# A change to a kernel

A Trainium2 kernel in Tile. Each change is traced through the code before it is run; then its result is given, and at the end why.

## The inputs

From the reference program:

~~~python
D_MODEL = 1024
BATCH = 1
SEQ = 2048
DEPTH = 1
N_MIXERS = 2
N_MEM = 256
MIX_WIDTH = D_MODEL
MEM_HEADS = 4
MEM_WIDTH = MIX_WIDTH // 4
MEM_HEAD_DIM = MEM_WIDTH // MEM_HEADS
MAIN_WIDTH = MIX_WIDTH - MEM_WIDTH
MLA_HEADS = 12
QK_NOPE = 64
QK_ROPE = 32
V_HEAD = MAIN_WIDTH // MLA_HEADS
Q_LORA = (3 * D_MODEL) // 8
KV_LORA = D_MODEL // 4
ROPE_THETA = 10000.0
Q_BLOCK = 128
FNET_GROUPS = 4
FNET_GROUP_DIM = MAIN_WIDTH // FNET_GROUPS
EPS = 1e-6
MLA_IN = Q_LORA + KV_LORA + QK_ROPE + MEM_WIDTH + MIX_WIDTH
FNET_IN = MAIN_WIDTH + MEM_WIDTH + MIX_WIDTH
kernel_name = "hybrid_mla_fnet_memory_encoder"
_drawn_inputs = setup_inputs
def setup_inputs(seed: int = 0) -> dict:
    key = jax.random.key(seed)
    ks = jax.random.split(key, 24)
    f32 = jnp.float32
    def w(k, shape, fan_in):
        return jax.random.normal(k, shape, f32) * (fan_in ** -0.5)
    def gain(k, n):
        return 1.0 + 0.02 * jax.random.normal(k, (n,), f32)
    x = jax.random.normal(ks[0], (BATCH, SEQ, D_MODEL), f32)
    mem = jax.random.normal(ks[1], (BATCH, N_MEM, D_MODEL), f32)
    offsets = jax.random.randint(ks[2], (BATCH, 1), 0, 1024, dtype=jnp.int32)
    positions = (jnp.arange(SEQ, dtype=jnp.int32)[None, :] + offsets).astype(jnp.int32)
    return {
        "x": x,
        "mem": mem,
        "positions": positions,
        "norm_g_l0": gain(ks[3], D_MODEL),
        "w_in_l0": w(ks[4], (D_MODEL, MLA_IN), D_MODEL),
        "q_norm_g_l0": gain(ks[5], Q_LORA),
        "kv_norm_g_l0": gain(ks[6], KV_LORA),
        "w_uq_l0": w(ks[7], (Q_LORA, MLA_HEADS * (QK_NOPE + QK_ROPE)), Q_LORA),
        "w_ukv_l0": w(ks[8], (KV_LORA, MLA_HEADS * (QK_NOPE + V_HEAD)), KV_LORA),
        "mem_norm_g_l0": gain(ks[9], D_MODEL),
        "w_mem_kv_l0": w(ks[10], (D_MODEL, 2 * MEM_WIDTH), D_MODEL),
        "w_out_l0": w(ks[11], (MIX_WIDTH, D_MODEL), MIX_WIDTH),
        "norm_g_l1": gain(ks[12], D_MODEL),
        "w_in_l1": w(ks[13], (D_MODEL, FNET_IN), D_MODEL),
        "w_fnet_l1": w(ks[14], (FNET_GROUPS, FNET_GROUP_DIM, FNET_GROUP_DIM), FNET_GROUP_DIM),
        "mem_norm_g_l1": gain(ks[15], D_MODEL),
        "w_mem_kv_l1": w(ks[16], (D_MODEL, 2 * MEM_WIDTH), D_MODEL),
        "w_out_l1": w(ks[17], (MIX_WIDTH, D_MODEL), MIX_WIDTH),
        "final_norm_g": gain(ks[18], D_MODEL),
    }
def setup_inputs(seed=0):
    import zlib
    import numpy as np
    out = dict(_drawn_inputs(seed))
    spreads = {}
    factors = {'norm_g_l0': 8.0,
     'q_norm_g_l0': 8.0,
     'kv_norm_g_l0': 8.0,
     'mem_norm_g_l0': 8.0,
     'final_norm_g': 2.903}
    for name, (base, spread) in spreads.items():
        noise = np.random.default_rng([zlib.crc32(name.encode()), seed]).standard_normal(out[name].shape)
        drawn = base * np.exp(spread * noise) if base else spread * noise
        out[name] = __import__('jax').numpy.asarray(drawn.astype(out[name].dtype))
    for name, factor in factors.items():
        out[name] = (out[name] * factor).astype(out[name].dtype)
    return out
~~~

## The kernel

This version passes the check below. Parts that the changes do not touch are left out, as marked.

~~~python
from contextlib import ExitStack
import concourse.bass as bass
import concourse.tile as tile
from concourse import mybir
from concourse.masks import make_identity
from concourse._compat import with_exitstack
F16 = mybir.dt.float16
F32 = mybir.dt.float32
BF16 = mybir.dt.bfloat16
I32 = mybir.dt.int32
AF = mybir.ActivationFunctionType
ALU = mybir.AluOpType
AX = mybir.AxisListType
PSUM = bass.MemoryType.PSUM
P = 128
SEQ = 2048
DM = 1024
NT = SEQ // P
NK = DM // P
# ... lines 20 to 23 left out
ROPE = 32
QKD = NOPE + ROPE
VD = 64
MHEADS = 4
QL = 384
# ... lines 29 to 35 stand in the diff
CH = 512
NCH = SEQ // CH
TPC = CH // P
WS = 64.0
IWS = 1.0 / WS
XS = 16.0
XW = 1.0 / (XS * WS)
BS = 1.0 / 16.0
# ... lines 44 to 57 left out
def kernel_body(ctx: ExitStack, tc: tile.TileContext, a, out: bass.AP):
# ... lines 59 to 62 left out
    w_in = a["w_in_l0"]
    sb = ctx.enter_context(tc.tile_pool(name="sb", bufs=1))
    ps = ctx.enter_context(tc.tile_pool(name="ps", bufs=1, space=PSUM))
    pin = [False]
# ... lines 67 to 77 left out
    vec, act, gps = Ordered(nc.vector), Ordered(nc.scalar), Ordered(nc.gpsimd)
    dram = ctx.enter_context(tc.tile_pool(name="dram", bufs=1, space=bass.MemoryType.DRAM))
    TAGS = {"B": 29, "V": 4, "W1": 9, "cn": 4, "st": 4, "sm": 2,
            "sc": 3, "m": 3, "pv": 2}
    cnt = [0]
    def T(tag, shape, dt):
        cnt[0] += 1
        return sb.tile(shape, dt, tag=tag, bufs=TAGS[tag], name=f"{tag}_{cnt[0]}")
    def PT(tag):
        cnt[0] += 1
        return ps.tile([P, 512], F32, tag=tag, bufs=TAGS[tag], name=f"ps_{tag}_{cnt[0]}")
    strict = [False]
    def mm(o, lhsT, rhs, start, stop):
        ins = nc.tensor.matmul(o, lhsT, rhs, start=start, stop=stop, skip_group_check=True)
        if strict[0]:
            tc.keep_in_program_order(ins)
        return ins
    def transpose(o, i):
        ins = nc.tensor.transpose(o, i, ident)
        if strict[0]:
            tc.keep_in_program_order(ins)
    def stt(o, i0, s, i1, op0, op1):
        vec.scalar_tensor_tensor(out=o, in0=i0, scalar=s, in1=i1, op0=op0, op1=op1)
    def tsc(o, i, s1, s2, op0, op1):
        vec.tensor_scalar(out=o, in0=i, scalar1=s1, scalar2=s2, op0=op0, op1=op1)
    def acopy(o, i, scale=1.0):
        act.activation(o, i, AF.Copy, scale=scale)
    def evac_hilo(hi, lo, p, scale=1.0):
# ... lines 106 to 120 left out
    cqT = sb.tile([P, 2, 3, SEQ], F16, tag="cq", bufs=1, name="cqT")
    ckvT = sb.tile([P, 2, 2, SEQ], F16, tag="ckv", bufs=1, name="ckvT")
    def load(o, i):
        tc.keep_in_program_order(nc.sync.dma_start(o, i))
# ... lines 125 to 132 left out
        vec.tensor_tensor(r, r, t, op=ALU.mult)
    def rms_rows(src, junk, n, scale=1.0):
        st = T("st", [P, 4], F32)
        act.activation(junk, src, AF.Square, scale=scale, accum_out=st[:, 0:1])
# ... lines 137 to 142 left out
        vec.tensor_scalar(out=xn, in0=xn, scalar1=r, scalar2=None, op0=ALU.mult)
        return hT
    def row_T(xn, hT, scale=1.0):
        for hf in range(2):
            pt = PT("m")
# ... lines 148 to 152 left out
    def split_w(hi, lo, src, s=WS):
        acopy(hi, src, s)
        stt(lo, src, s, hi, ALU.mult, ALU.subtract)
    def rope(t1, t2, c, s, pa, pb, pc):
        gps.tensor_tensor(pa, t1, c, op=ALU.mult)
        gps.tensor_tensor(pb, t2, s, op=ALU.mult)
        gps.tensor_tensor(pc, t1, s, op=ALU.mult)
        gps.tensor_tensor(t1, pa, pb, op=ALU.subtract)
        gps.tensor_tensor(pa, t2, c, op=ALU.mult)
        gps.tensor_tensor(t2, pa, pc, op=ALU.add)
    gcol = sb.tile([P, 2 * NK], F32, name="gcol")
    nc.sync.dma_start(gcol, a["gcols"])
    junk = sb.tile([P, QL], BF16, name="junk")
    raws = {}
    W1r = {}
    def load_xT(t):
        raws[t] = T("B", [P, DM], F32)
# ... lines 170 to 186 stand in the diff
    load(gc[:, QL:QL + KVL], a["kv_norm_g_l0"].partition_broadcast(P))
# ... lines 188 to 195 stand in the diff
        xs = T("V", [P, DM], F32)
        load(xs, x[t * P:(t + 1) * P, :])
        r = rms_rows(xs, xs, DM)
        gps.tensor_scalar(out=rt[:, t, 0:1], in0=r, scalar1=XW, scalar2=None, op0=ALU.mult)
    def make_tables():
# ... lines 201 to 210 left out
        vec.tensor_scalar(out=kf, in0=kf, scalar1=-MAGIC, scalar2=None, op0=ALU.add)
# ... lines 212 to 215 left out
        stt(kf, angf, -1.0, angf, ALU.mult, ALU.max)
        tsc(kf, kf, -1.0, PI / 2.0, ALU.mult, ALU.add)
        act.activation(ctab.rearrange("p t f -> p (t f)"), kf, AF.Sin)
    ops = {}
    def hilo(dst, src, eng):
# ... lines 221 to 232 stand in the diff
            gps.tensor_tensor(out, i0, i1, op=op)
        def two(name, src, eng):
# ... lines 235 to 243 stand in the diff
            w = T("B", [P, 2, DM], F16)
            hilo((w[:, 0], w[:, 1]), x0, vec)
            o["A11"] = (w[:, 0, 0:H], w[:, 1, 0:H])
            o["A12"] = (w[:, 0, H:DM], w[:, 1, H:DM])
            hs.extend((x0[:, 0:H], x0[:, H:DM], x1[:, 0:H], x1[:, H:DM]))
# ... lines 249 to 260 left out
    def prod_mm(ps_, i, an, wn, start, stop, blk, cols=None, js=range(4), fill=None):
        hi, lo = ops[i][an]
        for j in js:
# ... lines 264 to 266 left out
            wh, wl = blk(wn, j, 0), blk(wn, j, 1)
            if cols is None:
                o = ps_[:, 0:wh.shape[-1]]
            else:
                o, wh, wl = ps_[:, cols], wh[:, cols], wl[:, cols]
            mm(o, lo[:, js_], wh, start and j == 0, False)
# ... lines 273 to 371 stand in the diff
        khi, klo = krT
        evac_hilo(khi[NOPE:QKD, sl], klo[NOPE:QKD, sl], p2[0:ROPE, 2 * P:3 * P])
    kmem = [None]
    vmem = [None]
    wms = {}
# ... lines 377 to 384 left out
    def load_wmem(h, q):
        wf = T("V", [P, 4, QMEM], F32)
        src = a["w_mem_kv_l0"][q * 512:(q + 1) * 512, h * QMEM:(h + 1) * QMEM]
# ... lines 388 to 393 left out
    def wsl(k, h, hl, lo, n):
        return wms[h][k // 4][:, k % 4, hl, lo:lo + n]
    def mem_acc(h, q):
        if h == 0 and q == 0:
            kmem[0] = T("V", [NOPE + 1, 2, 2, 2, NMEM], F16)
            gps.memset(kmem[0][NOPE:NOPE + 1, :, :, 0, :], -MROW)
# ... lines 400 to 406 stand in the diff
                mT = memT[m]
                for i in range(2):
                    if h == 0:
                        o = pp[i][:, m * P:(m + 1) * P]
                        w = lambda hl: wsl(k, 0, hl, i * P, P)
# ... lines 412 to 438 left out
        def part(qt, kb):
            def f():
                if g.mcol is None:
                    g.mcol = T("st", [P, TPC, nkb], F32)
                pm = PT("m")
                mm(pm[:, 0:w], g.qhi[0:g.kd, qt * P:(qt + 1) * P], g.khi(kb * w, w), True, True)
                vec.tensor_reduce(g.mcol[:, qt, kb:kb + 1], pm[:, 0:w], axis=AX.X, op=ALU.max)
            return f
# ... lines 447 to 464 left out
    def scores(g, u):
# ... lines 466 to 478 left out
        act.activation(pf, s, AF.Exp, scale=g.scale)
        if cast:
            vec.tensor_copy(phl[:, 0, :], pf)
        eng = gps if (g.pool_every and ucount[0] % g.pool_every == 0) else vec
# ... lines 483 to 485 left out
    def pv(g, u):
# ... lines 487 to 491 left out
        W = 2 * VD + 1
# ... lines 493 to 497 left out
    def norm_pair(o3):
        sm = T("sm", [P, 2, VD], F32)
        rc = T("st", [P, 2, 1], F32)
        acopy(sm, o3[:, :, 0:VD])
        vec.reciprocal(rc, o3[:, :, 2 * VD:2 * VD + 1])
        vec.tensor_tensor(sm, o3[:, :, VD:2 * VD], sm, op=ALU.add)
# ... lines 504 to 515 stand in the diff
            self.pending = []
        def unit(self, g, u):
            scores(g, u)
            self.pending.append((g, u))
            if len(self.pending) > LAG:
                self.pop()
        def pop(self):
            g, u = self.pending.pop(0)
            pv(g, u)
            if u == g.nkeys // P - 1:
                evac(g)
# ... lines 527 to 530 left out
    mtile = []
    mtag = ["pv"]
    def mem_steps(t):
        st = {}
# ... lines 535 to 545 stand in the diff
        def kt(h, hl, o, n, e=0):
            return kmem[0][0:NOPE + e, h // 2, h % 2, hl, o:o + n]
        def mx():
            mc = T("st", [P, MHEADS], F32)
            for i in range(2):
# ... lines 551 to 554 left out
                vec.tensor_reduce(mc[:, 2 * i:2 * i + 2], pm.rearrange("p (j k) -> p j k", j=2),
                                        axis=AX.X, op=ALU.max)
# ... lines 557 to 564 left out
        def sc():
            q = st["q"]
            if not mtile:
                mtile.append(T("V", [P, 2, 2, CH], F16))
# ... lines 569 to 608 left out
    def load_wp(p):
        su = T("cn", [P, 3, 2 * QKD], F32)
        nc.sync.dma_start(su, a["wuq"][p].rearrange("(k p) c -> p k c", p=P))
        sk = T("cn", [P, 2, 2 * P], F32)
        nc.sync.dma_start(sk, a["wukv"][p].rearrange("(k p) c -> p k c", p=P))
        Ws[p] = (su, sk)
    def prep_w(p):
        if p not in Ws:
            load_wp(p)
        su, sk = Ws.pop(p)
        wu = T("W1", [P, 2, 3, 2 * QKD], F16)
        split_w(wu[:, 0], wu[:, 1], su)
        wk = T("W1", [P, 2, 2, 2 * P], F16)
        split_w(wk[:, 0], wk[:, 1], sk)
        Wp[p] = (wu, wk)
    def alloc_k(p):
        Kt[p] = [[T("B", [P, SEQ], F16) for _ in range(2)] if p or hd else list(krT) for hd in range(2)]
        for hd in range(2):
            gps.memset(Kt[p][hd][0][QKD:QKD + 1, :], -MROW)
        if p:
            copy_kr(p)
    def copy_kr(p):
        for hd in range(2):
            for new, old in zip(Kt[p][hd], krT):
                if new is not old:
                    nc.sync.dma_start(new[NOPE:QKD, :], old[NOPE:QKD, :])
        krT[:] = Kt[p][0]
    def alloc_v(p):
        Vt[p] = [T("V", [P, NT, 2 * VD + 1], F16) for _ in range(2)]
        for hd in range(2):
            gps.memset(Vt[p][hd][:, :, 2 * VD:2 * VD + 1], 1.0 / BS)
    def prep_k(p, c):
        wk = Wp[p][1]
        pk = PT("m")
        sl = slice(c * CH, (c + 1) * CH)
        for k in range(2):
            whi = wk[:, 0, k, 0:P]
            wlo = wk[:, 1, k, 0:P]
            mm(pk, wlo, ckvT[:, 0, k, sl], k == 0, False)
            mm(pk, whi, ckvT[:, 1, k, sl], False, False)
            mm(pk, whi, ckvT[:, 0, k, sl], False, k == 1)
        for hd in range(2):
            hi, lo = Kt[p][hd]
            evac_hilo(hi[0:NOPE, sl], lo[0:NOPE, sl], pk[hd * 64:(hd + 1) * 64, :], IWS)
# ... lines 653 to 669 left out
    def prep_q_steps(p, c):
# ... lines 671 to 674 left out
        def rope_nat():
# ... lines 676 to 684 left out
            W = TPC * RP
# ... lines 686 to 714 left out
    def mla_group(p, hd, c):
        g = Group()
        g.kd = QKD
        g.c, g.col = c, (p * 2 + hd) * VD
        g.nkeys, g.dim, g.scale = SEQ, QKD, SC_MLA
        hi, lo = Kt[p][hd]
# ... lines 721 to 732 left out
    fq, hq = [], []
    point = [0]
    def fill():
        point[0] += 1
        if hq and (hq[0][0] <= point[0] or not fq):
            hq.pop(0)[1]()
        elif fq:
# ... lines 740 to 834 stand in the diff
        for h in range(2):
            for q in range(2):
                fq.extend([lambda h=h, q=q: load_wmem(h, q), None, lambda h=h, q=q: mem_acc(h, q)])
    mwave = []
    for t in range(NT):
        mwave.extend([(5 * t + 3 * n, t, n) for n in range(5)])
    mwave.sort()
    mst = {}
    def mem_upto(t):
# ... lines 844 to 884 stand in the diff
        r = []
        for b in range(2):
            t = T("cn", [P, 2, 256], F32)
            rows = wo_in[(j + 4 * b) * P:(j + 4 * b + 1) * P, :].rearrange("p (b c) -> p b c", b=2)
# ... lines 889 to 900 left out
    def wo_diff(i):
        j, n = i // 2, i % 2
        r1, r2 = raw.pop(i)
        if not wot:
            wot.extend(T("B", [P, 2, 2, 512], F16) for _ in range(4))
# ... lines 906 to 914 stand in the diff
    def wo_base(i):
        j, n = i // 2, i % 2
        r1, r2 = raw.pop(i)
# ... lines 918 to 920 left out
        nsl = slice(n * 256, (n + 1) * 256)
        wo_hilo(w[:, j, 0, 0, nsl], w[:, j, 1, 0, nsl], r1[:, 0], gps)
        wo_hilo(w[:, j, 0, 1:3, nsl], w[:, j, 1, 1:3, nsl], r2, gps)
    def wo(name, k, hl):
# ... lines 925 to 929 left out
    for gi, (p, hd, c) in enumerate(order):
        slots = [[] for _ in range(16)]
# ... lines 932 to 943 left out
        if p + 1 < NPAIR:
# ... lines 945 to 947 left out
            if j in (1, 3):
                for n, u in ((0, 3), (1, 11)):
                    slots[u].append(lambda p=p, cc=(j // 2) * 2 + n: prep_k(p + 1, cc))
            if j in (5, 7):
                for n, u in ((0, 3), (1, 11)):
                    slots[u].append(lambda p=p, cc=((j - 4) // 2) * 2 + n: prep_v(p + 1, cc))
# ... lines 954 to 963 stand in the diff
                def f():
                    if "g" not in hold:
                        hold["g"] = mla_group(*key)
                        hold["s"] = max_steps(hold["g"])
                    hold["s"][n]()
# ... lines 969 to 972 left out
        for u in range(16):
            stream.unit(cur, u)
            for s in slots[u]:
                s()
# ... lines 977 to 1086 stand in the diff
        def comb(x0, x1, op, out=None):
            t = out if out is not None else T("cn", [P, 512], F32)
            vec.tensor_tensor(t, x0, x1, op=op)
# ... lines 1090 to 1105 left out
        def rest():
            a12 = tr(g1, 1)
            put("A12", a12, half[:, 1], vec)
# ... lines 1109 to 1158 stand in the diff
        p1, u2, u3 = e0[:, L], e0[:, R], e1[:, L]
        X, Y, Z = PT("pv" if i else "sc"), PT("sc"), PT("sc")
        prod(X, i, "A11", "B11", True, False)
        acopy(p1, X, SC)
# ... lines 1163 to 1171 left out
        if not last:
            rest = branch_T(i + 1)
# ... lines 1174 to 1180 left out
        stt(y1[:, L], Y, SC, y1[:, L], ALU.mult, ALU.add)
        if not last:
            finish(t1, y1, e1)
            prod(Z, i, "S4", "B22", False, True)
# ... lines 1185 to 1191 stand in the diff
    def rstd(n0, n1):
        st = T("st", [P, 4], F32)
        vec.tensor_reduce(st[:, 0:1], sq[:, n0:n1], axis=AX.X, op=ALU.add)
        tsc(st[:, 1:2], st[:, 0:1], 1.0 / DM, EPS, ALU.mult, ALU.add)
# ... lines 1196 to 1201 left out
    r1 = rstd(3, 5)
# ... lines 1203 to 1205 left out
    for n in range(2):
        cs = slice(n * 256, (n + 1) * 256)
        ys = slice(512 + n * 256, 512 + (n + 1) * 256)
        Z = PT("pv" if n else "sc")
# ... lines 1210 to 1214 left out
    vec.tensor_scalar(out=yg[:, L], in0=yg[:, L], scalar1=r0, scalar2=None, op0=ALU.mult)
# ... lines 1216 to 1219 left out
def kernel(**inputs):
# ... lines 1221 to 1226 left out
    def put(name, a):
        a = _np.ascontiguousarray(a)
        arrays[f"in_{name}_dram"] = a
        aps[name] = nc.dram_tensor(f"in_{name}_dram", a.shape, mybir.dt.from_np(a.dtype),
                                   kind="ExternalInput").ap()
# ... lines 1232 to 1237 stand in the diff
    wuq = _np.asarray(inputs["w_uq_l0"]).reshape(QL, NPAIR, 2, QKD)
    put("wuq", _np.concatenate([wuq[..., :NOPE].reshape(QL, NPAIR, 2 * NOPE),
                                wuq[..., NOPE:].reshape(QL, NPAIR, 2 * ROPE)], axis=2).transpose(1, 0, 2))
    put("wukv", _np.asarray(inputs["w_ukv_l0"]).reshape(KVL, NPAIR, 2, 2, VD).transpose(1, 0, 3, 2, 4)
# ... lines 1242 to 1249 left out
~~~

## The check

Each version is built for the chip and then run in the instruction-level simulator with its race detector on. The run must end, and the outputs must be finite and agree with the reference within bounds. A version can fail by a data race, a semaphore race, a deadlock, NaN or inf, wrong values, a read of memory that it has not written, or a refusal by the build. The simulator fills memory that was never written with NaN and refuses most reads of bytes that still belong to an earlier tile. Tile gives a tile its slot at its first write; tiles of one tag take their slots in the order in which the code first writes them, while other ready work may be reordered; a deadlock over slots is found when the kernel is built.

## Change 1, to the kernel above

~~~diff
--- before.py
+++ after.py
@@ -29,7 +29,8 @@
 KVL = 256
 QMEM = 256
 NW1 = QL + KVL + ROPE + QMEM
-HW1 = NW1 // 2
+NA = QL + ROPE
+NB = KVL + QMEM
 NPT = NT // 2
 GATE = 1024
 EPS = 1e-6
@@ -170,17 +171,11 @@
         load(raws[t], a["xT"][t])
     def load_w1(k):
         W1r[k] = T("B", [P, NW1], F32)
-        load(W1r[k], w_in[k * P:(k + 1) * P, 0:NW1])
-    KORD = (0, 4, 1, 5, 2, 6, 3, 7)
-    load_w1(0)
-    load_xT(0)
-    load_w1(4)
-    load_xT(1)
-    for k in KORD[2:6]:
+        load(W1r[k], a["w1"][k * P:(k + 1) * P, :])
+    for k in range(2):
         load_w1(k)
-    load_xT(2)
-    load_xT(3)
-    for k in KORD[6:]:
+        load_xT(k)
+    for k in range(2, NK):
         load_w1(k)
     gc = T("cn", [P, QL + KVL], F32)
     load(gc[:, 0:QL], a["q_norm_g_l0"].partition_broadcast(P))
@@ -188,8 +183,6 @@
     posi = T("cn", [P, 2 * NT], F32)
     load(posi[:, 0:NT].bitcast(I32), a["posT"])
     load(posi[:, NT:NT + 16], a["inv_freq"].partition_broadcast(P))
-    gx = sb.tile([P, NK], F32, name="gx")
-    vec.tensor_scalar(out=gx, in0=gcol[:, 0:NK], scalar1=XS, scalar2=None, op0=ALU.mult)
     vec.tensor_scalar(out=gcol, in0=gcol, scalar1=WS, scalar2=None, op0=ALU.mult)
     rt = sb.tile([P, NT, 3], F32, name="rt")
     def stats(t):
@@ -221,12 +214,7 @@
         acopy(dst[0], src)
         eng.tensor_tensor(dst[1], src, dst[0], op=ALU.subtract)
         return dst
-    def gain(xr):
-        x3 = xr.rearrange("p (k t) -> p k t", k=NK)
-        vec.tensor_tensor(x3, x3, gx.unsqueeze(2).to_broadcast([P, NK, P]), op=ALU.mult)
-    def scale(xr):
-        acopy(xr, xr, XS)
-    def x_steps(i, pre):
+    def x_steps(i):
         o = ops[i] = {}
         H = DM // 2
         def sub(out, i0, i1, op=ALU.subtract):
@@ -235,9 +223,10 @@
             w = T("W1", [P, 2, H], F16)
             o[name] = hilo((w[:, 0], w[:, 1]), src, eng)
         def first():
-            x0, x1 = raws[2 * i], raws[2 * i + 1]
-            pre(x0)
-            pre(x1)
+            for n in range(2):
+                xr = raws[2 * i + n] = T("V", [P, DM], F32)
+                load(xr, a["xT"][2 * i + n])
+                acopy(xr, xr, XS)
         hs = []
         def second():
             x0, x1 = raws.pop(2 * i), raws.pop(2 * i + 1)
@@ -273,99 +262,92 @@
             mm(o, hi[:, js_], wl, False, False)
             ins = mm(o, hi[:, js_], wh, False, stop and j == 3)
         return ins
-    W1b = {}
-    def w1(name, j, hl):
-        return W1b[(name, j)][:, hl, :]
-    def w1_row(k):
-        t = T("B", [P, 2, 2, HW1], F16)
-        r2 = W1r[k].rearrange("p (b c) -> p b c", b=2)
-        acopy(t[:, :, 0], r2, gcol[:, k:k + 1])
-        stt(t[:, :, 1], r2, gcol[:, k:k + 1], t[:, :, 0], ALU.mult, ALU.subtract)
-        for b in range(2):
-            W1b[("B%d%d" % (1 + k // 4, 1 + b), k % 4)] = t[:, b]
-    def w1_split(name, j, dst, src, eng):
-        W1b[(name, j)] = dst
-        hilo((dst[:, 0], dst[:, 1]), src, eng)
-    w1h, w1t = {}, {}
-    def w1_sum(n, j):
-        g, gg = gcol[:, j:j + 1], gcol[:, j + 4:j + 5]
-        if n == 0:
-            r1, r2 = W1r[j], W1r[j + 4]
-            w1h[j] = (r1[:, 0:HW1], r1[:, HW1:NW1], r2[:, 0:HW1], r2[:, HW1:NW1])
-            w1t[j] = T("B", [P, 2, 2, HW1], F16)
-        b11, b12, b21, b22 = w1h[j]
-        if n == 0:
-            gps.tensor_tensor(b11, b12, b11, op=ALU.subtract)
-            acopy(b22, b22, gg)
-        elif n == 1:
-            stt(b12, b12, g, b22, ALU.mult, ALU.subtract)
-            stt(b22, b11, g, b22, ALU.mult, ALU.subtract)
-            acopy(w1t[j][:, 0, 0], b22)
-        elif n == 2:
-            W1b[("T2", j)] = d = w1t[j][:, 0]
-            vec.tensor_tensor(d[:, 1], b22, d[:, 0], op=ALU.subtract)
-        elif n == 3:
-            if j % 2 == 0:
-                w1t["T3"] = T("B", [P, 2, 2, HW1], F16)
-            w1_split("T3", j, w1t["T3"][:, j % 2], b12, vec if j % 2 else gps)
-        elif n == 4:
-            d = W1b[("T1", j)] = w1t[j][:, 1]
-            acopy(d[:, 0], b11, g)
-            stt(d[:, 1], b11, g, d[:, 0], ALU.mult, ALU.subtract)
-        else:
-            stt(b21, b21, gg, b22, ALU.mult, ALU.add)
-            w1_split("T4", j, W1b[("B12", j)], b21, gps)
+    W1 = [T("B", [P, 2, NW1], F16) for _ in range(NK)]
+    hTs = {}
     A = {}
+    def w1_hi(k):
+        acopy(W1[k][:, 0], W1r[k], gcol[:, k:k + 1])
+    def w1_lo(k):
+        stt(W1[k][:, 1], W1r[k], gcol[:, k:k + 1], W1[k][:, 0], ALU.mult, ALU.subtract)
+    def x_hi(t):
+        if t not in raws:
+            load_xT(t)
+        hTs[t] = T("B", [P, 2, NK, P], F16)
+        ins = nc.scalar.activation(hTs[t][:, 0].rearrange("p k t -> p (k t)"), raws[t], AF.Copy, scale=XS)
+        if t > 1:
+            tc.keep_in_program_order(ins)
+    def x_lo(t):
+        h2 = hTs[t].rearrange("p a k t -> p a (k t)")
+        stt(h2[:, 1], raws.pop(t), XS, h2[:, 0], ALU.mult, ALU.subtract)
+    def split_x(t):
+        x_hi(t)
+        x_lo(t)
+    def mm1a(pp, t, k, which, xl, wl, st, sp):
+        w = W1[k][:, wl, 0:NA] if which == 0 else W1[k][:, wl, NA:NW1]
+        mm(pp[which][:, 0:w.shape[-1]], hTs[t][:, xl, k, :], w, st, sp)
+    def gemm1a(pp, t, which):
+        for k in range(NK):
+            if k % 2:
+                fill()
+            mm1a(pp, t, k, which, 1, 0, k == 0, False)
+            mm1a(pp, t, k, which, 0, 1, False, False)
+            mm1a(pp, t, k, which, 0, 0, False, k == NK - 1)
+    def start1a():
+        pps = {}
+        def part(t, k, xl, wl):
+            for w in range(2):
+                mm1a(pps[t], t, k, w, xl, wl, k == 0 and xl == wl == 0, k == NK - 1 and wl == 1)
+        for k in range(NK):
+            w1_hi(k)
+            if k < 2:
+                x_hi(k)
+                pps[k] = (PT("sc"), PT("pv"))
+                x_lo(k)
+            w1_lo(k)
+            if k == 1:
+                part(1, 0, 0, 0)
+                part(1, 0, 1, 0)
+                part(1, 0, 0, 1)
+            for xl, wl in ((0, 0), (1, 0), (0, 1)):
+                for t in range(min(k + 1, 2)):
+                    part(t, k, xl, wl)
+        return pps
     def a_tile(c, j):
         if (c, j) not in A:
             A[(c, j)] = T("B", [P, TPC, 256], F32)
         return A[(c, j)]
+    def a_row(t, j):
+        return a_tile(t // TPC, j)[:, t % TPC, :]
+    def qrow(t):
+        return a_row(t, 3)
     rows = {}
-    H1 = HW1
-    CR = NW1 - QMEM - HW1
-    def qrow(t):
-        return a_tile(t // TPC, 3)[:, t % TPC, :]
-    def c11(i, X):
-        acopy(rows[2 * i][:, 0:H1], X[:, 0:H1])
-    def c_right(t, Z):
-        r = rows[t]
-        vec.tensor_tensor(r[:, H1:H1 + CR], r[:, H1:H1 + CR], Z[:, 0:CR], op=ALU.add)
-        vec.tensor_tensor(qrow(t), r[:, H1 + CR:NW1], Z[:, CR:H1], op=ALU.add)
-    def c21(i, Y):
-        r = rows[2 * i + 1]
-        vec.tensor_tensor(r[:, 0:H1], r[:, 0:H1], Y[:, 0:H1], op=ALU.add)
-    def p1(i, X):
-        rows[2 * i] = T("B", [P, NW1], F32)
-        rows[2 * i + 1] = T("B", [P, NW1], F32)
-        acopy(rows[2 * i + 1][:, 0:H1], X[:, 0:H1])
-    def u_(i, t, Y):
-        vec.tensor_tensor(rows[t][:, H1:NW1], Y[:, 0:H1], rows[2 * i + 1][:, 0:H1], op=ALU.add)
     krT = [None]
-    def post_a(t):
-        r = rows[t]
+    def post_a(t, pp):
+        pA, pB = pp
+        r = rows[t] = T("B", [P, NA + KVL], F32)
         st = T("st", [P, 8], F32)
-        act.activation(junk, r[:, 0:QL], AF.Square, scale=rt[:, t, 0:1], accum_out=st[:, 0:1])
-        act.activation(junk[:, 0:KVL], r[:, QL:QL + KVL], AF.Square, scale=rt[:, t, 0:1], accum_out=st[:, 1:2])
+        act.activation(junk, pA[:, 0:QL], AF.Square, scale=rt[:, t, 0:1], accum_out=st[:, 0:1])
+        act.activation(junk[:, 0:KVL], pB[:, 0:KVL], AF.Square, scale=rt[:, t, 0:1], accum_out=st[:, 1:2])
         tsc(st[:, 2:3], st[:, 0:1], 1.0 / QL, EPS, ALU.mult, ALU.add)
         tsc(st[:, 3:4], st[:, 1:2], 1.0 / KVL, EPS, ALU.mult, ALU.add)
         rsqrt(st[:, 2:4], st[:, 4:6], st[:, 6:8])
         vec.tensor_scalar(out=st[:, 4:6], in0=st[:, 4:6], scalar1=rt[:, t, 0:1], scalar2=None, op0=ALU.mult)
-        stt(r[:, 0:QL], r[:, 0:QL], st[:, 4:5], gc[:, 0:QL], ALU.mult, ALU.mult)
-        stt(r[:, QL:QL + KVL], r[:, QL:QL + KVL], st[:, 5:6], gc[:, QL:QL + KVL], ALU.mult, ALU.mult)
-        kr = r[:, QL + KVL:QL + KVL + ROPE]
-        acopy(kr, kr, rt[:, t, 0:1])
+        stt(r[:, 0:QL], pA[:, 0:QL], st[:, 4:5], gc[:, 0:QL], ALU.mult, ALU.mult)
+        kr = r[:, QL:NA]
+        acopy(kr, pA[:, QL:NA], rt[:, t, 0:1])
+        stt(r[:, NA:], pB[:, 0:KVL], st[:, 5:6], gc[:, QL:QL + KVL], ALU.mult, ALU.mult)
+        acopy(qrow(t), pB[:, KVL:NB], rt[:, t, 0:1])
         sm = T("sm", [P, 3, 16], F32)
         rope(kr[:, 0:16], kr[:, 16:32], ctab[:, t, :], stab[:, t, :], sm[:, 0], sm[:, 1], sm[:, 2])
     def post_b(t):
         cn = rows.pop(t)
-        kr = cn[:, QL + KVL:QL + KVL + ROPE]
         p1 = PT("m")
         for j in range(3):
             transpose(p1[:, j * P:(j + 1) * P], cn[:, j * P:(j + 1) * P])
         p2 = PT("m")
         for j in range(2):
-            transpose(p2[:, j * P:(j + 1) * P], cn[:, QL + j * P:QL + (j + 1) * P])
-        transpose(p2[0:ROPE, 2 * P:3 * P], kr)
+            transpose(p2[:, j * P:(j + 1) * P], cn[:, NA + j * P:NA + (j + 1) * P])
+        transpose(p2[0:ROPE, 2 * P:3 * P], cn[:, QL:NA])
         sl = slice(t * P, (t + 1) * P)
         evac_hilo(cqT[:, 0, :, sl], cqT[:, 1, :, sl], p1[:, 0:QL].rearrange("p (j t) -> p j t", j=3))
         evac_hilo(ckvT[:, 0, :, sl], ckvT[:, 1, :, sl], p2[:, 0:KVL].rearrange("p (j t) -> p j t", j=2))
@@ -400,7 +382,7 @@
             vmem[0] = T("cn", [P, 2, MHEADS, 2 * VD + 1], F16)
             gps.memset(vmem[0][:, :, :, 2 * VD:2 * VD + 1], 1.0 / BS)
         if q == 0:
-            wms["p"] = (PT("m"), PT("m"))
+            wms["p"] = (PT("pv"), PT("pv"))
         pp = wms["p"]
         for k in range(q * 4, q * 4 + 4):
             for m in range(2):
@@ -504,12 +486,12 @@
         return [(j, sm[:, j, :], rc[:, j, :]) for j in range(2)]
     def evac(g):
         W = 2 * VD + 1
+        at = a_tile(g.c, g.col // 256)
         for i in range(2):
             o3 = g.pv[i][:, 0:2 * W].rearrange("p (q w) -> p q w", q=2)
-            at = a_tile(g.c, g.col // 256)
             for j, sm, r in norm_pair(o3):
-                vec.tensor_scalar(out=at[:, i * 2 + j, g.col % 256:g.col % 256 + VD], in0=sm, scalar1=r,
-                                        scalar2=None, op0=ALU.mult)
+                gs = at[:, i * 2 + j, g.col % 256:g.col % 256 + VD]
+                stt(gs, sm, r, gs, ALU.mult, ALU.mult)
     LAG = 3
     class Stream:
         def __init__(self):
@@ -535,11 +517,9 @@
         W = 2 * VD + 1
         def qm():
             q = st["q"] = T("W1", [NOPE + 1, MHEADS, 2, P], F16)
-            qn = T("cn", [P, QMEM], F32)
-            acopy(qn, qrow(t), rt[:, t, 0:1])
             pt = PT("m")
             for i in range(2):
-                transpose(pt[:, i * P:(i + 1) * P], qn[:, i * P:(i + 1) * P])
+                transpose(pt[:, i * P:(i + 1) * P], qrow(t)[:, i * P:(i + 1) * P])
             for j in range(2):
                 evac_hilo(q[0:NOPE, j::2, 0, :], q[0:NOPE, j::2, 1, :],
                           pt[j * 64:(j + 1) * 64, 0:2 * P].rearrange("p (i t) -> p i t", i=2))
@@ -740,95 +720,127 @@
             f = fq.pop(0)
             if f is not None:
                 f()
-    def first_pair():
-        C = [[PT("pv"), PT("pv")], [PT("m"), PT("m")]]
-        hl = []
-        def x_hl(t):
-            xr = raws.pop(t)
-            w = T("B", [P, 2, DM], F16)
-            acopy(w[:, 0], xr, XS)
-            stt(w[:, 1], xr, XS, w[:, 0], ALU.mult, ALU.subtract)
-            hl.append(w)
-        def part(k, t):
+    Wg = {}
+    wgt, wgr, wgs = {}, {}, {}
+    scr = {n: dram.tile([P, 4, 2, w], F16, name="scr_" + n) for n, w in (("b1", 512), ("b2", DM))}
+    def wg_load(j):
+        r = wgr[j] = [T("B", [P, GATE], F32) for _ in range(2)]
+        for b in range(2):
+            load(r[b], w_in[(j + 4 * b) * P:(j + 4 * b + 1) * P, NW1:NW1 + GATE])
+    def wg_base(j):
+        g, gg = gcol[:, j:j + 1], gcol[:, j + 4:j + 5]
+        r1, r2 = wgr[j]
+        d1 = T("W1", [P, 2, 512], F16)
+        split_w(d1[:, 0], d1[:, 1], r1[:, 0:512], g)
+        nc.sync.dma_start(scr["b1"][:, j], d1)
+        d2 = T("B", [P, 2, DM], F16)
+        split_w(d2[:, 0], d2[:, 1], r2, gg)
+        nc.sync.dma_start(scr["b2"][:, j], d2)
+    def wg_put(name, j, dst, src, eng):
+        Wg[(name, j)] = hilo((dst[:, 0], dst[:, 1]), src, eng)
+    def wg_sum1(j):
+        g, gg = gcol[:, j:j + 1], gcol[:, j + 4:j + 5]
+        r1, r2 = wgr[j]
+        wgs[j] = b11, b12, b21, b22 = r1[:, 0:512], r1[:, 512:], r2[:, 0:512], r2[:, 512:]
+        gps.tensor_tensor(b11, b12, b11, op=ALU.subtract)
+        acopy(b22, b22, gg)
+        stt(b12, b12, g, b22, ALU.mult, ALU.subtract)
+        stt(b22, b11, g, b22, ALU.mult, ALU.subtract)
+        wgt[j] = T("B", [P, 2, 2, 512], F16)
+        wg_put("T2", j, wgt[j][:, 0], b22, gps)
+    def wg_sum2(j):
+        g, gg = gcol[:, j:j + 1], gcol[:, j + 4:j + 5]
+        b11, b12, b21, b22 = wgs.pop(j)
+        d = wgt[j][:, 1]
+        acopy(d[:, 0], b11, g)
+        stt(d[:, 1], b11, g, d[:, 0], ALU.mult, ALU.subtract)
+        Wg[("T1", j)] = (d[:, 0], d[:, 1])
+        w = T("B", [P, 2, 2, 512], F16)
+        wg_put("T3", j, w[:, 0], b12, gps)
+        stt(b21, b21, gg, b22, ALU.mult, ALU.add)
+        wg_put("T4", j, w[:, 1], b21, vec)
+        wgr.pop(j)
+    def wg_reload():
+        for j in range(4):
+            d = T("B", [P, 2, 2, 512], F16)
+            for hl in range(2):
+                nc.sync.dma_start(d[:, 0, hl], scr["b1"][:, j, hl])
+                nc.sync.dma_start(d[:, 1, hl], scr["b2"][:, j, hl, 0:512])
+            for n, b in enumerate(("B11", "B21")):
+                Wg[(b, j)] = (d[:, n, 0], d[:, n, 1])
+        for j in range(0, 4, 2):
+            d = T("B", [P, 2, 2, 512], F16)
             for n in range(2):
-                o = C[t][n][:, 0:HW1]
-                name, j = "B%d%d" % (1 + k // 4, 1 + n), k % 4
-                wh, wl = w1(name, j, 0), w1(name, j, 1)
-                xs = slice(k * P, (k + 1) * P)
-                mm(o, hl[t][:, 0, xs], wh, k == KORD[0], False)
-                mm(o, hl[t][:, 1, xs], wh, False, False)
-                mm(o, hl[t][:, 0, xs], wl, False, k == KORD[-1])
-        xs = x_steps(1, scale)
-        w1_row(KORD[0])
-        x_hl(0)
-        part(KORD[0], 0)
-        w1_row(KORD[1])
-        part(KORD[1], 0)
-        x_hl(1)
-        part(KORD[0], 1)
-        part(KORD[1], 1)
-        def row(k):
-            w1_row(k)
-            for t in range(2):
-                part(k, t)
-        row(1)
-        row(5)
-        row(2)
-        w1_sum(0, 0)
-        row(6)
-        xs[0]()
-        w1_sum(1, 0)
-        w1_sum(0, 1)
-        xs[1]()
-        row(3)
-        w1_sum(2, 0)
-        row(7)
-        w1_sum(1, 1)
-        w1_sum(0, 2)
-        xs[2]()
-        w1_sum(2, 1)
-        w1_sum(1, 2)
-        w1_sum(0, 3)
-        w1_sum(2, 2)
-        w1_sum(1, 3)
-        w1_sum(2, 3)
-        def evac():
-            for t in range(2):
-                rows[t] = T("B", [P, NW1], F32)
-                acopy(rows[t][:, 0:H1], C[t][0][:, 0:H1])
-                acopy(rows[t][:, H1:H1 + CR], C[t][1][:, 0:CR])
-                acopy(qrow(t), C[t][1][:, CR:H1])
-        return evac
-    def pair(i, hooks={}):
+                nc.sync.dma_start(d[:, n], scr["b2"][:, j + n, :, 512:])
+                Wg[("B22", j + n)] = (d[:, n, 0], d[:, n, 1])
+    def wg(name, j, hl):
+        return Wg[(name, j)][hl]
+    def silu(src, t, h):
+        tmp = T("B", [P, 2, 512], F32)
+        th, e = tmp[:, 0], tmp[:, 1]
+        act.activation(th, src, AF.Tanh, scale=rt[:, t, 1:2])
+        act.activation(e, src, AF.Relu, scale=rt[:, t, 2:3])
+        act.activation(th, th, AF.Abs)
+        act.activation(e, e, AF.Exp, scale=-1.0)
+        stt(e, src, rt[:, t, 1:2], e, ALU.mult, ALU.mult)
+        for q in range(2):
+            qs = slice(q * 256, (q + 1) * 256)
+            o = a_row(t, 2 * h + q)
+            if 2 * h + q < 3:
+                stt(o, th[:, qs], 1.0, e[:, qs], ALU.add, ALU.mult)
+            else:
+                stt(e[:, qs], th[:, qs], 1.0, e[:, qs], ALU.add, ALU.mult)
+                gps.tensor_tensor(o, o, e[:, qs], op=ALU.mult)
+    def add(o, i0, i1):
+        vec.tensor_tensor(o, i0, i1, op=ALU.add)
+    def gate_pair(i, after={}):
+        t0, t1 = 2 * i, 2 * i + 1
         X, Y, Z = PT("sc"), PT("sc"), PT("sc")
-        t0, t1 = 2 * i, 2 * i + 1
-        for n, (ps_, an, wn, st, sp, after) in enumerate((
-                (X, "A11", "B11", True, False, lambda: p1(i, X)),
-                (Y, "S2", "T2", True, False, lambda: u_(i, t0, Y)),
-                (X, "A12", "B21", False, True, lambda: c11(i, X)),
-                (Y, "S3", "T3", False, False, lambda: u_(i, t1, Y)),
-                (Z, "S1", "T1", True, False, lambda: c_right(t1, Z)),
-                (Y, "A22", "T4", False, True, lambda: c21(i, Y)),
-                (Z, "S4", "B22", False, True, lambda: c_right(t0, Z)))):
-            prod_mm(ps_, i, an, wn, st, sp, w1, fill=fill)
-            after()
-            for f in hooks.get(n, ()):
-                f()
+        run = lambda ps_, an, wn, st, sp: prod_mm(ps_, i, an, wn, st, sp, wg, fill=fill)
+        q1, u2, u3 = [T("cn", [P, 512], F32) for _ in range(3)]
+        if i:
+            run(X, "A11", "B11", True, False)
+            acopy(q1, X)
+            run(Z, "S1", "T1", True, False)
+            run(Y, "S2", "T2", True, False)
+            add(u2, Y, q1)
+            run(Y, "S3", "T3", False, False)
+            add(u3, Y, q1)
+            add(u3, u3, Z)
+            silu(u3, t1, 1)
+            run(Y, "A22", "T4", False, True)
+        else:
+            run(Z, "S1", "T1", True, False)
+            run(Y, "S2", "T2", True, False)
+            acopy(u2, Y)
+            run(Y, "S3", "T3", False, False)
+            acopy(u3, Y)
+            add(u3, u3, Z)
+            run(Y, "A22", "T4", False, True)
+            run(X, "A11", "B11", True, False)
+            acopy(q1, X)
+            add(u3, u3, q1)
+            silu(u3, t1, 1)
+            add(u2, u2, q1)
+        add(q1, q1, Y)
+        silu(q1, t1, 0)
+        run(X, "A12", "B21", False, True)
+        silu(X, t0, 0)
+        run(Z, "S4", "B22", False, True)
+        add(u2, u2, Z)
+        silu(u2, t0, 1)
+    spill = dram.tile([NCH, 2, P, TPC, 256], F32, name="spill")
+    def spill_A(c):
+        for j in (1, 2):
+            nc.sync.dma_start(spill[c, j - 1], A.pop((c, j)))
+    def reload_A():
+        for j in (1, 2):
+            for c in range(NCH):
+                nc.sync.dma_start(a_tile(c, j), spill[c, j - 1])
     first = {}
     def first_max():
         first["g"] = mla_group(0, 0, 0)
         fq.extend(max_steps(first["g"]))
-    pin[0] = True
-    evac0 = first_pair()
-    sums = lambda n: [lambda j=j: w1_sum(n, j) for j in range(4)]
-    def unpin():
-        pin[0] = False
-    load_xT(4)
-    load_xT(5)
-    xs = x_steps(2, scale)
-    pair(1, {0: [evac0] + sums(3), 1: sums(4), 2: sums(5) + [unpin, lambda: stats(0), lambda: stats(1)],
-             3: [make_tables, xs[0], xs[1]], 4: [lambda: stats(2), lambda: stats(3)], 5: [xs[2]],
-             6: [lambda: (load_xT(6), load_xT(7)), lambda: stats(4), lambda: stats(5)]})
     def mem_prep():
         for m in range(2):
             fq.extend([lambda m=m: load_mem(m), None, None, lambda m=m: mem_T(m)])
@@ -844,41 +856,69 @@
         while mwave and mwave[0][1] <= t:
             _, u, n = mwave.pop(0)
             fq.append(lambda u=u, n=n: mst.setdefault(u, mem_steps(u) if u not in mst else None)[n]())
+    pps = start1a()
+    split_x(2)
+    make_tables()
+    stats(0)
+    stats(1)
+    for t in range(NT):
+        strict[0] = t > 1
+        if t < NT - 3:
+            split_x(t + 3)
+        if t + 2 < NT:
+            stats(t + 2)
+        pp = pps.get(t)
+        if pp is None:
+            pp = (PT("sc"), PT("sc"))
+            for w in range(2):
+                gemm1a(pp, t, w)
+        post_a(t, pp)
+        hq.append((point[0] + 4, lambda t=t: post_b(t)))
+        if t == 0:
+            mem_prep()
+        if t > 1:
+            mem_upto(t - 1)
+        if 5 <= t < 13:
+            j = (t - 5) // 2
+            if t % 2:
+                wg_load(j)
+                wg_base(j)
+                wg_sum1(j)
+            else:
+                wg_sum2(j)
+        if t == 14:
+            xs = x_steps(0)
+            for f in xs:
+                f()
+    mem_upto(NT - 1)
+    wg_reload()
+    for i, c in ((1, 0.5), (2, -1.0)):
+        vec.tensor_scalar(out=rt[:, :, i:i + 1], in0=rt[:, :, 0:1], scalar1=c, scalar2=None, op0=ALU.mult)
     for i in range(NPT):
-        strict[0] = i > 1
-        if i > 1:
-            hooks = {}
-            if i + 1 < NPT:
-                xs = x_steps(i + 1, scale)
-                hooks = {1: [xs[0]], 2: [xs[1]], 3: [xs[2]], 5: [lambda t=t: stats(t) for t in (2 * i + 2, 2 * i + 3)]}
-            if i + 2 < NPT:
-                hooks[4] = [lambda: (load_xT(2 * i + 4), load_xT(2 * i + 5))]
-            pair(i, hooks)
-        for t in (2 * i + 1, 2 * i):
-            post_a(t)
-            hq.append((point[0] + (9 if t % 2 else 13), lambda t=t: post_b(t)))
-        if i == 0:
-            mem_prep()
-        if i > 0:
-            mem_upto(2 * i - 1)
-    load_wp(0)
-    mem_upto(NT - 1)
-    rest = [lambda: (prep_w(0), alloc_k(0))] + [lambda c=c: prep_k(0, c) for c in range(2)] + prep_q_steps(0, 0)
-    rest += [lambda: copy_kr(0), lambda: prep_k(0, 2), lambda: prep_k(0, 3), lambda: alloc_v(0)]
-    rest += [lambda c=c: prep_v(0, c) for c in range(NCH)]
-    rest += [first_max]
-    for n, f in enumerate(rest):
-        fq.insert(min(2 + 2 * n, len(fq)), f)
+        if i == NPT - 2:
+            fq.extend([lambda: load_wp(0), None, None, lambda: prep_w(0)])
+        if i == NPT - 1:
+            fq.extend([lambda: (alloc_k(0), copy_kr(0))])
+            fq.extend([lambda c=c: prep_k(0, c) for c in range(NCH)])
+            fq.extend(prep_q_steps(0, 0))
+            fq.append(lambda: alloc_v(0))
+            fq.append(first_max)
+            fq.extend([lambda c=c: prep_v(0, c) for c in range(NCH)])
+        if i + 1 < NPT:
+            for s in x_steps(i + 1):
+                s()
+        gate_pair(i)
+        if i % 2:
+            spill_A(i // 2)
     while hq or fq:
         fill()
-    mems = []
     mtag[0] = "m"
     strict[0] = False
     order = [(p, hd, c) for p in range(NPAIR) for c in range(NCH) for hd in range(2)]
     cur = first["g"]
     wot = []
     wob = {}
-    wo_in = w_in[:, NW1:NW1 + GATE]
+    wo_in = a["w_out_l0"]
     raw = {}
     def load_wo(i):
         j, n = i // 2, i % 2
@@ -906,9 +946,9 @@
             wob["t"] = sb.tile([P, 4, 2, 2, 512], F16, tag="ckv", bufs=1, name="wob_t")
         sub = lambda o, x0, x1: gps.tensor_tensor(o, x0, x1, op=ALU.subtract)
         tc.keep_in_program_order(sub(r1[:, 0], r1[:, 1], r1[:, 0]))
-        sub(r1[:, 1], r1[:, 1], r2[:, 1])
-        sub(r2[:, 1], r1[:, 0], r2[:, 1])
-        gps.tensor_tensor(r2[:, 0], r2[:, 0], r2[:, 1], op=ALU.add)
+        sub(r1[:, 1], r2[:, 1], r1[:, 1])
+        sub(r2[:, 1], r2[:, 1], r1[:, 0])
+        sub(r2[:, 0], r2[:, 0], r2[:, 1])
         nsl = slice(n * 256, (n + 1) * 256)
         wo_hilo(wot[j][:, 0, :, nsl], wot[j][:, 1, :, nsl], r1, gps)
         wo_hilo(wob["t"][:, j, 0, :, nsl], wob["t"][:, j, 1, :, nsl], r2, nc.scalar)
@@ -954,10 +994,8 @@
         for g, u, f, i in WO_AT:
             if g == gi:
                 slots[u].append(lambda f=f, i=i: (load_wo, wo_diff, wo_base)[f](i))
-        if gi == len(order) - 1:
-            slots[3].append(lambda: (load_xT(0), load_xT(1)))
-            for u, s in zip((7, 9, 11), x_steps(0, gain)):
-                slots[u].append(s)
+        if gi == 0:
+            reload_A()
         if gi + 1 < len(order):
             hold = {}
             def mk(n, key):
@@ -977,110 +1015,16 @@
         if gi + 1 < len(order):
             cur = hold["g"]
     stream.flush()
-    wv = []
-    vb = {}
-    scr = {n: dram.tile([P, 4, 2, w, 512], F16, name="scr_" + n) for n, w in (("t", 2), ("b", 3))}
-    vo_in = a["w_out_l0"]
-    def vo_load(i):
-        j, n = i // 2, i % 2
-        r = T("B", [P, 4, 256], F32)
-        for b in range(2):
-            src = vo_in[(j + 4 * b) * P:(j + 4 * b + 1) * P, :].rearrange("p (b c) -> p b c", b=2)
-            nc.sync.dma_start(r[:, 2 * b:2 * b + 2], src[:, :, n * 256:(n + 1) * 256])
-        return r
-    def vo_hilo(hi, lo, src):
-        acopy(hi, src, WS)
-        stt(lo, src, WS, hi, ALU.mult, ALU.subtract)
-    def vo_diff(i):
-        j, n = i // 2, i % 2
-        nsl = slice(n * 256, (n + 1) * 256)
-        r = vo_load(i)
-        sub = lambda o, x0, x1: gps.tensor_tensor(o, x0, x1, op=ALU.subtract)
-        sub(r[:, 0], r[:, 1], r[:, 0])
-        sub(r[:, 1], r[:, 3], r[:, 1])
-        sub(r[:, 3], r[:, 3], r[:, 0])
-        sub(r[:, 2], r[:, 2], r[:, 3])
-        if not wv:
-            wv.extend(T("V", [P, 2, 2, 512], F16) for _ in range(4))
-        vo_hilo(wv[j][:, 0, :, nsl], wv[j][:, 1, :, nsl], r[:, 0:2])
-        s = T("B", [P, 2, 2, 256], F16)
-        vo_hilo(s[:, 0], s[:, 1], r[:, 2:4])
-        for hl in range(2):
-            nc.sync.dma_start(scr["t"][:, j, hl, :, nsl], s[:, hl])
-    def vo_base(i):
-        j, n = i // 2, i % 2
-        nsl = slice(n * 256, (n + 1) * 256)
-        r = vo_load(i)
-        s = T("B", [P, 2, 3, 256], F16)
-        vo_hilo(s[:, 0, 0], s[:, 1, 0], r[:, 0])
-        vo_hilo(s[:, 0, 1:3], s[:, 1, 1:3], r[:, 2:4])
-        for hl in range(2):
-            nc.sync.dma_start(scr["b"][:, j, hl, :, nsl], s[:, hl])
-    def vo_base_load():
-        vb["b"] = [T("B", [P, 2, 2, 512], F16) for _ in range(4)]
-        vb["c"] = [T("B", [P, 2, 2, 512], F16) for _ in range(2)]
-        for j in range(4):
-            nc.sync.dma_start(vb["b"][j], scr["b"][:, j, :, 0:2, :])
-            nc.sync.dma_start(vb["c"][j // 2][:, j % 2], scr["b"][:, j, :, 2, :])
-    def vo_diff_load():
-        vb["t"] = sb.tile([P, 4, 2, 2, 512], F16, tag="ckv", bufs=1, name="vob_t")
-        for j in range(4):
-            nc.sync.dma_start(vb["t"][:, j], scr["t"][:, j])
-    def vo(name, k, hl):
-        if name in ("T1", "T3"):
-            return wv[k][:, hl, ("T1", "T3").index(name), :]
-        if name in ("T4", "T2"):
-            return vb["t"][:, k, hl, ("T4", "T2").index(name), :]
-        if name == "B22":
-            return vb["c"][k // 2][:, k % 2, hl, :]
-        return vb["b"][k][:, hl, ("B11", "B21").index(name), :]
-    def silu(src, t, h):
-        tmp = T("B", [P, 2, 512], F32)
-        th, e = tmp[:, 0], tmp[:, 1]
-        act.activation(th, src, AF.Tanh, scale=rt[:, t, 1:2])
-        act.activation(e, src, AF.Relu, scale=rt[:, t, 2:3])
-        act.activation(th, th, AF.Abs)
-        act.activation(e, e, AF.Exp, scale=-1.0)
-        stt(e, src, rt[:, t, 1:2], e, ALU.mult, ALU.mult)
-        stt(e, th, 1.0, e, ALU.add, ALU.mult)
-        for q in range(2):
-            at = A[(t // TPC, 2 * h + q)][:, t % TPC, :]
-            gps.tensor_tensor(at, at, e[:, q * 256:(q + 1) * 256], op=ALU.mult)
-    def add(o, i0, i1):
-        vec.tensor_tensor(o, i0, i1, op=ALU.add)
-    def gate_pair(i):
-        t0, t1 = 2 * i, 2 * i + 1
-        X, Y, Z = PT("sc"), PT("sc"), PT("sc")
-        run = lambda ps_, an, wn, st, sp: prod_mm(ps_, i, an, wn, st, sp, wo, fill=fill)
-        q1, u2, u3 = [T("cn", [P, 512], F32) for _ in range(3)]
-        run(X, "A11", "B11", True, False)
-        acopy(q1, X)
-        run(Z, "S1", "T1", True, False)
-        run(Y, "S2", "T2", True, False)
-        add(u2, Y, q1)
-        run(Y, "S3", "T3", False, False)
-        add(u3, Y, q1)
-        add(u3, u3, Z)
-        silu(u3, t1, 1)
-        run(Y, "A22", "T4", False, True)
-        add(q1, q1, Y)
-        silu(q1, t1, 0)
-        run(X, "A12", "B21", False, True)
-        silu(X, t0, 0)
-        run(Z, "S4", "B22", False, True)
-        add(u2, u2, Z)
-        silu(u2, t0, 1)
-    for i, c in ((1, 0.5), (2, -1.0)):
-        vec.tensor_scalar(out=rt[:, :, i:i + 1], in0=rt[:, :, 0:1], scalar1=c, scalar2=None, op0=ALU.mult)
-    held = {}
+    gf = T("V", [P, DM], F32)
+    nc.scalar.dma_start(gf, a["final_norm_g"].partition_broadcast(P))
+    SC = IWS / BS
     def branch_T(i):
         o = {}
         g1, g2 = 2 * i, 2 * i + 1
         def tr(t, h):
             pt = PT("m")
             for k in range(4):
-                at = A[(t // TPC, 2 * h + k // 2)][:, t % TPC, (k % 2) * P:(k % 2 + 1) * P]
-                transpose(pt[:, k * P:(k + 1) * P], at)
+                transpose(pt[:, k * P:(k + 1) * P], a_row(t, 2 * h + k // 2)[:, (k % 2) * P:(k % 2 + 1) * P])
             return pt
         def put(name, p, dst, eng):
             o[name] = hilo((dst[:, 0:4 * P], dst[:, 4 * P:8 * P]), p, eng)
@@ -1109,50 +1053,27 @@
             s4 = comb(a12, s2, ALU.subtract)
             put("S4", s4, T("W1", [P, 8 * P], F16), gps)
         return rest
-    strict[0] = True
-    for i in range(NPT):
-        if i + 1 < NPT:
-            load_xT(2 * i + 2)
-            load_xT(2 * i + 3)
-        for n in range(3):
-            k = 3 * i + n
-            if k < 8:
-                fq.append(lambda k=k: vo_diff(k))
-            elif k < 16:
-                fq.append(lambda k=k: vo_base(k - 8))
-        if i == NPT - 1:
-            vo_base_load()
-        if i + 1 < NPT:
-            for s in x_steps(i + 1, gain):
-                s()
-        if i == NPT - 1:
-            fq.extend([None] * 16)
-            fq.append(lambda: vo_diff_load())
-            fq.append(lambda: held.update(r=branch_T(0)))
-            fq.append(lambda: held["r"]())
-        gate_pair(i)
-    SC = IWS / BS
     chain = [None]
     def prod(ps_, i, an, wn, start, stop, cols=None):
-        args = (ps_, i, an, wn, start, stop, vo, cols)
+        args = (ps_, i, an, wn, start, stop, wo, cols)
         if chain[0] is None or start:
             chain[0] = prod_mm(*args)
         else:
             with tc.issue_after(chain[0].ins):
                 chain[0] = prod_mm(*args)
-    yt = sb.tile([P, 5, DM], F32, tag="cq", bufs=1, name="yt")
-    gf = yt[:, 4]
+    gf = T("V", [P, DM], F32)
     nc.scalar.dma_start(gf, a["final_norm_g"].partition_broadcast(P))
     L, R = slice(0, 512), slice(512, DM)
     def finish(t, y, junk):
         r = rms_rows(y, junk, DM)
         stt(y, y, r, gf, ALU.mult, ALU.mult)
         nc.sync.dma_start(outf[t * P:(t + 1) * P, :], y)
+    branch_T(0)()
     for i in range(NT // 2):
         strict[0] = i > 0
         t0, t1 = 2 * i, 2 * i + 1
         last = i == NT // 2 - 1
-        y0, y1 = yt[:, (i % 2) * 2], yt[:, (i % 2) * 2 + 1]
+        y0, y1 = T("B", [P, DM], F32), T("B", [P, DM], F32)
         nc.sync.dma_start(y0, x[t0 * P:(t0 + 1) * P, :])
         nc.sync.dma_start(y1, x[t1 * P:(t1 + 1) * P, :])
         e0, e1 = T("B", [P, DM], F32), T("B", [P, DM], F32)
@@ -1185,7 +1106,7 @@
             stt(y0[:, R], Z, SC, y0[:, R], ALU.mult, ALU.add)
             finish(t0, y0, e0)
     i, t0, t1 = NT // 2 - 1, NT - 2, NT - 1
-    yg = yt[:, (NPT % 2) * 2]
+    yg = T("B", [P, DM], F32)
     sq = T("st", [P, 8], F32)
     def square(y, junk, cs, n):
         act.activation(junk[:, cs], y[:, cs], AF.Square, accum_out=sq[:, n:n + 1])
@@ -1232,6 +1153,9 @@
     for name in _INS:
         put(name, _np.asarray(inputs[name]))
     x = _np.asarray(inputs["x"])[0]
+    w = _np.asarray(inputs["w_in_l0"])
+    put("w1", _np.concatenate([w[:, 0:QL], w[:, QL + KVL:QL + KVL + ROPE], w[:, QL:QL + KVL],
+                               w[:, QL + KVL + ROPE:NW1]], axis=1))
     put("xT", x.reshape(NT, P, NK, P).transpose(0, 3, 2, 1).reshape(NT, P, DM))
     put("gcols", _np.concatenate([_np.asarray(inputs[n]).reshape(NK, P).T
                                   for n in ("norm_g_l0", "mem_norm_g_l0")], axis=1))
~~~

### Trace

1. The diff, hunk by hunk:
   - Constants: `HW1` gives way to `NA` = 384+32 = 416 and `NB` = 256+256 = 512.
   - Loads: `load_w1` reads a host-permuted `w1`. `gx`, `gain` and `scale` go. `x_steps.first` loads into "V" tiles.
   - Phase A: the Strassen-like product becomes a plain product over `W1` and `hTs` ("B"). `post_a` reads PSUM, and `rows` is [P, 672].
   - `post_b` slices move. The memory accumulators move to "pv".
   - `evac` multiplies into the gate already in A.
   - `qm` reads `qrow` directly.
   - The gate is computed before attention from `Wg`. DRAM scratch `scr` holds weights, and `spill` holds A columns 1 and 2.
   - `wo_in` becomes `w_out_l0`, with new signs in `wo_diff`. The `vo_*` code and the late gate go.
   - `gf`, `y0`, `y1` and `yg` move to "V" and "B".

2. Permuted columns. `w1` is q(384), rope(32), kv(256), mem(256). `mm1a` takes 0:416 for A and 416:928 for B, widths 416 and 512. The Trainium skill's PSUM page allows 512 fp32 per bank, so both fit. `post_a` reads `pA[:, 0:QL]`, `pA[:, QL:NA]`, `pB[:, 0:KVL]` and `pB[:, KVL:NB]`, which match. `post_b` transposes kv at `NA + j * P`, which is where `r[:, NA:]` was written, and rope at `QL:NA`. These agree.

3. Start flags in `start1a`. At k=0 only t=0 runs, with (0,0) first: `k == 0 and xl == wl == 0` starts both banks. At k=1, `part(1, 0, 0, 0)` starts t=1 before its other parts. Middle k=4 has neither flag. At k=7 the last part is (0,1), which stops. Each accumulator has its own tile: two "sc" and two "pv". The first start therefore clears no other group.

4. Are PSUM slots short in phase A? t=0 and t=1 hold 2 "sc" and 2 "pv". At t=2 the code takes 2 "sc" after `post_a(0)` and `post_a(1)` are written. Later trips take 2 of 3. The memory accumulators take 2 "pv" after those readers. Closed.

5. "B" slots (29, about 4 KiB each). After the first loads there are 10; with `W1` (8) and two `hTs`, 20. At t=11, after `wg_load`, `wg_base` and `wg_sum1`:
   - `W1` 8, `A(c,3)` 3
   - kept gate tiles 6, `wgr` 2, `d2` 1, `wgt` 1
   - `hTs` 3, `rows` 1

   With the two `krT` tiles the sum is 27. At t=12, with `split_x(15)`, it is 8+3+9+4+1+1 and the two `krT` = 28. Memory weights were consumed by early fills: eight fills per trip. After the loop `W1` dies, and `wg_reload` adds 6 to A 4, `Wg` 8 and the x tiles. Then each chunk adds 4 A tiles and `spill_A` removes 2. Room remains on the printed lines.

6. Gate weights, signs. `wg_sum1` gives b11 = B12-B11, b22 = gg·B22, b12 = g·B12-b22, then b22 = g·b11-old b22. `wg_sum2` gives T4 = gg·B21+b22. These are exactly the removed `w1_sum` equations, and `x_steps` keeps its sums. `wg_base` reads `r1` and `r2` before they are overwritten. `scr` is a tile in the DRAM pool, so `wg_reload`, issued later, depends on those writes. B11 and B21 go to `d[:, 0]` and `d[:, 1]`, and B22 to `scr["b2"]` columns 512:.

7. Gate products. For i=0, u2 and u3 are copied from Y before and after S3. X then gives q1, which is added to both. `q1 + Y` after A22 is C21. X after A12 is C11. Z after S4 gives C12. For i=1 and i=7 the other branch gives the same sums. Each add has one PSUM operand, which the PSUM page requires of VectorE. GpSimd reads only SBUF here.

8. Does `silu` meet column 3 before the memory output? `2 * h + q < 3` overwrites columns 0 to 2; column 3 is multiplied. `mem_upto(14)` stops at key 75, so about 14 steps, of tiles 12 to 15, are queued when gate 0 begins. Gate 0 touches tiles 0 and 1, already done. The queue drains during gate 0, long before gates 6 and 7 reach those tiles.

9. "W1" (9 slots) at gate 0. `x_steps(0)` and then `x_steps(1)` are fully traced before `gate_pair(0)`, while memory steps that need `q` remain, and `strict[0]` is still True from t=15. Could a queued step's matmul wait for a `q` slot that only a later gate matmul frees? The operands through `two` number perhaps four or five per pair; the calls are left out. With four, by step 14.1: 4 new, 3 or fewer old, `q` of 13 and 14, thus 9. With five, the total could pass 9. The removed vo loop also built `x_steps(i + 1)` before `gate_pair(i)`, but without `q` tiles. The printed lines do not decide it; this risk stays open.

10. "cn" (4 slots). In gate 0, q1, u2 and u3 plus `vmem` make 4; `gc` ended with `post_a(15)`. In gate 6, `load_wp` adds su and sk while three are live. sk waits for a gate column whose release does not read sk. The rope steps in gate 7 use unseen tags.

11. "V" (4 slots). `kmem`, `mtile` and two x tiles make 4 at t=14, and the last `stats` was at t=13. `alloc_v(0)` takes 2 in gate 7, after the memory tiles are finished. Both `gf` tiles come when the older pair's two slots are free. The first is loaded and never read, which is harmless.

12. Reload. `spill_A(c)` follows gate 2c+1, when all `silu` writes of that chunk are traced. `reload_A` allocates 8 tiles at gi=0 and reads tracked DRAM. Group 0 evacuates into (0,0), which was never spilled; all 16 A tiles then exist for `evac` and `branch_T`. The "B" count is 16 + 8 K tiles + 4 of `mla_alloc` = 28, and later 4 `wot` stand in place of 4 K tiles.

13. Output weights. The new `wo_diff` gives T1 = B12-B11, T3 = B22-B12, T2 = B22-T1 and T4 = B21-T2, the removed `vo_diff` values in the order `branch_T` was paired with. `wo` reads can go on to the end without holding up another tile, because `yt` no longer takes tag "cq" and the vo tile no longer takes "ckv".

14. Weighing. Layout, sums, gate order and DRAM round trips close. The riskiest new access is the A reload, closed by the tracked `spill` tile and by `spill_A` following the gate. The remaining hazard is a slot cycle on "W1" (or "cn") under strict matmul order, which the printed lines leave undecided. The forecast is a pass, with deadlock as the alternative.

Verdict before the run: it passes the check (chance of passing: 64 in 100).

### Result

The version deadlocked.

~~~text
DeadlockException: Deadlock detected!
Tile W1_466_3361 (needed by I-3362, InstActivation from kernel.py::74) is waiting for a slot of tag 'W1' of pool 'sb' (bufs=9); all of that tag's slots are held by W1_426_3113, W1_427_3119, W1_428_3123, W1_430_3129, W1_433_3137, W1_462_3345, W1_463_3351, W1_464_3355, W1_465_3358.
Tile V_528_3796 (needed by I-3797, InstDMACopy from kernel.py::125) is waiting for a slot of tag 'V' of pool 'sb' (bufs=4); all of that tag's slots are held by V_133_1052, V_459_3336, V_527_3793, V_85_600.
If the tiles on a line above must be live at the same time, raise bufs= for their tag or give some of them another tag.
  line 1170, in kernel: with _tile.TileContext(nc, schedule_with_timeline_sim=True) as tc:
~~~

## Trying a fix

Step 9 found this cycle. `W1_466` is likely the fifth operand of `x_steps(1)`, behind its four, 462 to 465; 426, 427, 428 and 430 are likely pair 0's, and 433 a queued `q`. `V_528` queues behind the stuck `V_459`. Tracing `x_steps(i + 1)` after `gate_pair(i)` breaks it.

~~~diff
--- before.py
+++ after.py
@@ -905,8 +905,8 @@
             fq.append(first_max)
             fq.extend([lambda c=c: prep_v(0, c) for c in range(NCH)])
+        gate_pair(i)
         if i + 1 < NPT:
             for s in x_steps(i + 1):
                 s()
-        gate_pair(i)
         if i % 2:
             spill_A(i // 2)
~~~

Every product that frees pair i's five "W1" tiles is now written before the next pair asks for slots, and the memory queue should drain in gate 0, so five plus about three `q` tiles fit nine. The "V" line should go with it. The operand values are unchanged. Gate 7 remains the risk: `alloc_k` and the query steps meet x(7) with "B" near 29 and "W1" near nine, which left-out lines decide. Chance of passing: 66 in 100.

The patched version passed the check.

The pass confirms the order that step 9 questioned. It does not confirm the split of names, marked likely, or the gate 7 counts of "B" and "W1", which guess at left-out lines; the patched version was not run on a chip. The patch cures the cycle but adds more order than needed: the steps could likely stand between products, as in the removed `pair(i, hooks)`. It likely gives up much of the overlap of the next pair's splits with this gate's products.

## Why change 1 failed

A tile waiting for a slot must not stand, in a fixed engine order or in its tag's order of first writes, ahead of work that the slot's release needs; this follows from slots being given at first write, in code order within a tag, and from `strict[0]`, which fixes the matmul order.

The removed late loop also wrote the next split before the gate. It was protected because no `q` was live and, in the gates that had a next split, its fills were weight work, with no matmul and no "W1" tile, so the products could finish and free their operands: after the first S1 product, 5 + 5 less its operand is 9. The new gate runs its fills from the memory queue, so a live `q` takes the last slot. The products that would free pair 0's other four tiles likely stand in the strict matmul order behind memory steps that wait for a later `q`, and tiles of one tag are first written in code order, so that `q` waits behind `W1_466`. Parts of the memory steps are left out, so this path is inferred.

On a chip. The build stops while the instructions are being ordered, so no program exists and nothing reaches a chip.

The trace in hindsight. Step 9 found the place but stopped at "perhaps four or five per pair; the calls are left out" and "The printed lines do not decide it". The operand names were printed: `gate_pair` uses A11, A12, S1, S2, S3, S4 and A22, and the printed lines of `x_steps` put A11 and A12 in a "B" tile. That leaves five, each of which likely goes through `two`, whose body allocates `T("W1", [P, 2, H], F16)`. With a live `q`, five per pair do not fit nine slots. Step 14 then forecast a pass with that open.

Step 5 miscounts, though harmlessly: column 3 of A exists from `post_a` on, so each chunk adds three A tiles, not four, before `spill_A` removes two. Step 7 says that each add has one PSUM operand, but `add(u3, u3, q1)` and `add(u2, u2, q1)` for i=0 have none. That is harmless, because VectorE may take at most one tensor input from PSUM and need not take any. The "cn" cycle named in step 14 is not in the message, and the patched version keeps those lines.

To carry over. When a change puts operand preparation for the next iteration ahead of the current products, count the operands of the contested tag that the product calls of both iterations name, add every other live tile of that tag, subtract the operands whose products can finish without work queued behind that preparation, and compare with `bufs`.
